# Layer-0 middle-tile attention: both head groups' transposes ahead of both value products, with a second staging buffer for the softmax weights

A Trainium2 kernel in raw Bass, reviewed for correctness before it was run.

## The reference

~~~python
import jax, jax.numpy as jnp
from jax import lax
import numpy as np
D_MODEL = 1024
BATCH = 1
SEQ = 256
DEPTH = 2
N_META = 16
N_A_LAYERS = DEPTH // 2
N_B_LAYERS = DEPTH - N_A_LAYERS
N_HEADS = 8
HEAD_DIM = D_MODEL // N_HEADS
N_KV_HEADS = 2
GROUP = N_HEADS // N_KV_HEADS
ROPE_THETA = 500000.0
IDX_HEADS = 4
IDX_DIM = 64
INDEX_TOPK = 256
Q_BLOCK = 128
PEER_HEADS = 8
PEER_QUERY_DIM = 256
PEER_HALF = PEER_QUERY_DIM // 2
N_KEYS = 128
N_EXPERTS = N_KEYS * N_KEYS
PEER_TOPK = 16
PEER_CHUNK = 128
RMS_EPS = 1e-6
A_Q = N_HEADS * HEAD_DIM
A_K = N_KV_HEADS * HEAD_DIM
A_V = N_KV_HEADS * HEAD_DIM
A_QI = IDX_HEADS * IDX_DIM
A_KI = IDX_DIM
A_WI = IDX_HEADS
A_COLS = A_Q + A_K + A_V + A_QI + A_KI + A_WI
A_SPLITS = [A_Q, A_Q + A_K, A_Q + A_K + A_V, A_Q + A_K + A_V + A_QI, A_Q + A_K + A_V + A_QI + A_KI]
kernel_name = "yoco_dsa_stickbreak_peer_meta"
def rms_norm(x, gain):
    xf = x.astype(jnp.float32)
    y = xf * lax.rsqrt(jnp.mean(xf * xf, axis=-1, keepdims=True) + RMS_EPS)
    return (y * gain.astype(jnp.float32)).astype(x.dtype)
def partial_rope(x, pos):
    d = x.shape[-1]
    r = d // 4
    half = r // 2
    inv = ROPE_THETA ** (-jnp.arange(half, dtype=jnp.float32) * 2.0 / r)
    ang = pos[:, None] * inv[None, :]
    cos = jnp.cos(ang)[None, :, None, :]
    sin = jnp.sin(ang)[None, :, None, :]
    xf = x.astype(jnp.float32)
    x1 = xf[..., :half]
    x2 = xf[..., half:r]
    out = jnp.concatenate([x1 * cos - x2 * sin, x2 * cos + x1 * sin, xf[..., r:]], axis=-1)
    return out.astype(x.dtype)
def to_blocks(a):
    b, t = a.shape[:2]
    a = a.reshape((b, t // Q_BLOCK, Q_BLOCK) + a.shape[2:])
    return jnp.moveaxis(a, 1, 0)
def from_blocks(a):
    a = jnp.moveaxis(a, 0, 1)
    return a.reshape((a.shape[0], a.shape[1] * a.shape[2]) + a.shape[3:])
def dsa_attention(hn, w_in, q_gain, k_gain, w_o, pos, topk):
    b, t, _ = hn.shape
    proj = hn @ w_in
    q, k, v, qi, ki, wi = jnp.split(proj, A_SPLITS, axis=-1)
    q = partial_rope(rms_norm(q.reshape(b, t, N_HEADS, HEAD_DIM), q_gain), pos)
    k = partial_rope(rms_norm(k.reshape(b, t, N_KV_HEADS, HEAD_DIM), k_gain), pos)
    v = v.reshape(b, t, N_KV_HEADS, HEAD_DIM)
    qi = partial_rope(qi.reshape(b, t, IDX_HEADS, IDX_DIM), pos) * (IDX_DIM ** -0.5)
    ki = partial_rope(ki.reshape(b, t, 1, IDX_DIM), pos)[:, :, 0]
    wi = wi * (IDX_HEADS ** -0.5)
    key_pos = jnp.arange(t)
    gather = jax.vmap(lambda a, i: a[i])
    def block(args):
        qb, qib, wib, t0 = args
        qpos = t0 + jnp.arange(Q_BLOCK)
        causal = key_pos[None, :] <= qpos[:, None]
        score = jnp.einsum('bqhd,bsd->bqhs', qib.astype(jnp.float32), ki.astype(jnp.float32))
        score = jnp.einsum('bqhs,bqh->bqs', jax.nn.relu(score), wib.astype(jnp.float32))
        score = jnp.where(causal[None], score, -jnp.inf)
        _, sel = lax.top_k(score, topk)
        valid = sel <= qpos[None, :, None]
        k_sel = gather(k, sel)
        v_sel = gather(v, sel)
        qg = qb.reshape(b, Q_BLOCK, N_KV_HEADS, GROUP, HEAD_DIM)
        logits = jnp.einsum('bqhgd,bqnhd->bqhgn', qg, k_sel).astype(jnp.float32) * (HEAD_DIM ** -0.5)
        logits = jnp.where(valid[:, :, None, None, :], logits, -jnp.inf)
        p = jax.nn.softmax(logits, axis=-1).astype(v.dtype)
        o = jnp.einsum('bqhgn,bqnhd->bqhgd', p, v_sel)
        return o.reshape(b, Q_BLOCK, N_HEADS * HEAD_DIM)
    starts = jnp.arange(t // Q_BLOCK) * Q_BLOCK
    o = lax.map(block, (to_blocks(q), to_blocks(qi), to_blocks(wi), starts))
    return from_blocks(o) @ w_o
def stick_breaking_attention(hn, w_q, w_o, k, v):
    b, t, _ = hn.shape
    q = (hn @ w_q).reshape(b, t, N_KV_HEADS, GROUP, HEAD_DIM)
    key_pos = jnp.arange(t)
    def block(args):
        qb, t0 = args
        qpos = t0 + jnp.arange(Q_BLOCK)
        causal = key_pos[None, :] < qpos[:, None]
        z = jnp.einsum('bqhgd,bshd->bhgqs', qb, k).astype(jnp.float32) * (HEAD_DIM ** -0.5)
        log_keep = jnp.where(causal, jax.nn.log_sigmoid(-z), 0.0)
        between = lax.cumsum(log_keep, axis=4, reverse=True) - log_keep
        a = jnp.where(causal, jnp.exp(jax.nn.log_sigmoid(z) + between), 0.0).astype(v.dtype)
        o = jnp.einsum('bhgqs,bshd->bqhgd', a, v)
        return o.reshape(b, Q_BLOCK, N_HEADS * HEAD_DIM)
    starts = jnp.arange(t // Q_BLOCK) * Q_BLOCK
    o = lax.map(block, (to_blocks(q), starts))
    return from_blocks(o) @ w_o
def peer_ffn(hn, w_q, subkeys, u, v):
    b, t, d = hn.shape
    n = b * t
    xt = hn.reshape(n, d)
    q = (xt @ w_q).reshape(n, PEER_HEADS, 2, PEER_HALF)
    s = jnp.einsum('nhcd,ckd->nhck', q, subkeys).astype(jnp.float32)
    s_top, i_top = lax.top_k(s, PEER_TOPK)
    cand = s_top[:, :, 0, :, None] + s_top[:, :, 1, None, :]
    cand_id = i_top[:, :, 0, :, None] * N_KEYS + i_top[:, :, 1, None, :]
    best, pick = lax.top_k(cand.reshape(n, PEER_HEADS, PEER_TOPK * PEER_TOPK), PEER_TOPK)
    ids = jnp.take_along_axis(cand_id.reshape(n, PEER_HEADS, PEER_TOPK * PEER_TOPK), pick, axis=-1)
    g = jax.nn.softmax(best, axis=-1).astype(hn.dtype)
    n_chunks = n // PEER_CHUNK
    def chunk(args):
        xc, ic, gc = args
        u_sel = u[ic]
        v_sel = v[ic]
        act = jax.nn.gelu(jnp.einsum('cd,ced->ce', xc, u_sel), approximate=False) * gc
        return jnp.einsum('ce,ced->cd', act, v_sel)
    out = lax.map(chunk, (xt.reshape(n_chunks, PEER_CHUNK, d),
                          ids.reshape(n_chunks, PEER_CHUNK, PEER_HEADS * PEER_TOPK),
                          g.reshape(n_chunks, PEER_CHUNK, PEER_HEADS * PEER_TOPK)))
    return out.reshape(b, t, d)
def setup_inputs(seed: int = 0) -> dict:
    key = jax.random.key(seed)
    ks = jax.random.split(key, 20)
    f32 = jnp.float32
    hd = N_HEADS * HEAD_DIM
    def nrm(k, shape, scale):
        return jax.random.normal(k, shape, f32) * scale
    def gain(k, shape):
        return 1.0 + 0.02 * jax.random.normal(k, shape, f32)
    return {
        "x": nrm(ks[0], (BATCH, SEQ, D_MODEL), 1.0),
        "meta_tokens": nrm(ks[1], (N_META, D_MODEL), 1.0),
        "a_norm": gain(ks[2], (N_A_LAYERS, D_MODEL)),
        "a_w_in": nrm(ks[3], (N_A_LAYERS, D_MODEL, A_COLS), D_MODEL ** -0.5),
        "a_q_norm": gain(ks[4], (N_A_LAYERS, HEAD_DIM)),
        "a_k_norm": gain(ks[5], (N_A_LAYERS, HEAD_DIM)),
        "a_w_o": nrm(ks[6], (N_A_LAYERS, hd, D_MODEL), hd ** -0.5),
        "kv_norm": gain(ks[7], (D_MODEL,)),
        "kv_w": nrm(ks[8], (D_MODEL, 2 * N_KV_HEADS * HEAD_DIM), D_MODEL ** -0.5),
        "b_norm": gain(ks[9], (N_B_LAYERS, D_MODEL)),
        "b_w_q": nrm(ks[10], (N_B_LAYERS, D_MODEL, hd), D_MODEL ** -0.5),
        "b_w_o": nrm(ks[11], (N_B_LAYERS, hd, D_MODEL), hd ** -0.5),
        "ffn_norm": gain(ks[12], (DEPTH, D_MODEL)),
        "peer_w_q": nrm(ks[13], (DEPTH, D_MODEL, PEER_HEADS * PEER_QUERY_DIM), D_MODEL ** -0.5),
        "peer_subkeys": nrm(ks[14], (DEPTH, 2, N_KEYS, PEER_HALF), PEER_HALF ** -0.5),
        "peer_u": nrm(ks[15], (DEPTH, N_EXPERTS, D_MODEL), D_MODEL ** -0.5),
        "peer_v": nrm(ks[16], (DEPTH, N_EXPERTS, D_MODEL), 0.1),
    }
def reference(x, meta_tokens, a_norm, a_w_in, a_q_norm, a_k_norm, a_w_o, kv_norm, kv_w,
              b_norm, b_w_q, b_w_o, ffn_norm, peer_w_q, peer_subkeys, peer_u, peer_v):
    b, s, d = x.shape
    t = s + N_META
    t_pad = -(-t // Q_BLOCK) * Q_BLOCK
    h = jnp.concatenate([jnp.broadcast_to(meta_tokens[None].astype(x.dtype), (b, N_META, d)), x], axis=1)
    h = jnp.pad(h, ((0, 0), (0, t_pad - t), (0, 0)))
    pos = jnp.arange(t_pad, dtype=jnp.float32)
    topk = min(INDEX_TOPK, s // 4)
    shared_k = None
    shared_v = None
    for layer in range(DEPTH):
        if layer < N_A_LAYERS:
            h = h + dsa_attention(rms_norm(h, a_norm[layer]), a_w_in[layer], a_q_norm[layer],
                                  a_k_norm[layer], a_w_o[layer], pos, topk)
        else:
            j = layer - N_A_LAYERS
            h = h + stick_breaking_attention(rms_norm(h, b_norm[j]), b_w_q[j], b_w_o[j], shared_k, shared_v)
        h = h + peer_ffn(rms_norm(h, ffn_norm[layer]), peer_w_q[layer], peer_subkeys[layer],
                         peer_u[layer], peer_v[layer])
        if layer == N_A_LAYERS - 1:
            kv = (rms_norm(h, kv_norm) @ kv_w).reshape(b, t_pad, 2 * N_KV_HEADS, HEAD_DIM)
            shared_k, shared_v = jnp.split(kv, 2, axis=2)
    return h[:, N_META:N_META + s]
_drawn_inputs = setup_inputs
def setup_inputs(seed=0):
    import zlib
    import numpy as np
    out = dict(_drawn_inputs(seed))
    spreads = {}
    factors = {'a_q_norm': 8.0, 'a_k_norm': 8.0, 'kv_norm': 4.544, 'b_norm': 8.0, 'ffn_norm': 5.525}
    for name, (base, spread) in spreads.items():
        noise = np.random.default_rng([zlib.crc32(name.encode()), seed]).standard_normal(out[name].shape)
        drawn = base * np.exp(spread * noise) if base else spread * noise
        out[name] = __import__('jax').numpy.asarray(drawn.astype(out[name].dtype))
    for name, factor in factors.items():
        out[name] = (out[name] * factor).astype(out[name].dtype)
    return out
~~~

## The kernel before

This version passed the check below.

Parts that the change does not touch are left out, as marked.

~~~python
from contextlib import ExitStack
import concourse.bass as bass
from concourse import mybir
F32 = mybir.dt.float32
U32 = mybir.dt.uint32
ALU = mybir.AluOpType
ACT = mybir.ActivationFunctionType
AX = mybir.AxisListType
P = 128
D = 1024
KC = D // P
META = 16
TILES = 3
NT = [META, P, P]
OFF = [0, META, META + P]
T = META + 2 * P
KEYS = [META, META + P, T]
HEADS = 8
KV = 2
GROUP = HEADS // KV
IDX_HEADS = 4
TOPK = 64
Q_COLS = HEADS * 128
A_COLS = 1860
EXPERTS = 16384
NKEYS = 128
SEL = 16
GT = 16
SCALE = 128.0 ** -0.5
IDX_SCALE = 1.0 / 16.0
EPS = 1e-6
NEG = -1.0e30
MASKED = -3.0e38
TAKEN = -3.4e38
TAKEN_BELOW = -3.2e38
WB = 6
XC = META + P
UP_STEPS = 15
# ... lines 39 to 45 left out
def build(nc, x, meta, a_norm, a_w_in, a_q_norm, a_k_norm, a_w_o, kv_norm, kv_w, b_norm, b_w_q, b_w_o,
# ... lines 47 to 49 left out
    with ExitStack() as ctx:
        def sb(name, cols, dt=F32, rows=P):
            return ctx.enter_context(nc.sbuf_tensor(name, [rows, cols], dt))
        def sem(name):
            return ctx.enter_context(nc.semaphore(name))
        bank = ctx.enter_context(nc.psum_tensor("banks", [P, 8, 512], F32))
# ... lines 56 to 68 left out
        QT = qt_t[:, :].rearrange("p (c g m) -> p c g m", c=2, m=P)
        QTw = qt_t[:, :].rearrange("p (c g h t) -> p c g h t", c=2, h=HEADS, t=GT)
        dg_t = sb("diagonals", 16 * P)
        DG = dg_t[:, :].rearrange("p (k m) -> p k m", m=P)
        l_t = sb("logits", GROUP * T)
        L = l_t[:, :].rearrange("p (h k) -> p h k", k=T)
        re_t = sb("index_scores_and_softplus", 2 * GROUP * T)
        r_t, e_t = re_t[:, 0:GROUP * T], re_t[:, GROUP * T:2 * GROUP * T]
        E4 = e_t.rearrange("p (h k) -> p h k", k=T)
        SC, WK = e_t[:, 0:T], e_t[:, T:2 * T]
# ... lines 79 to 83 left out
        PT = pt_t[:, :].rearrange("p (j m) -> p j m", m=512)
        TMP = pt_t[:, 0:1280]
# ... lines 86 to 88 left out
        PJ = {(1, "all"): qt_t[:, 0:1920], (0, "k"): qt_t[:, 1920:3840], (0, "q"): o_t[1][:, 0:Q_COLS],
              (2, "k"): re_t[:, 256:2176], (2, "q"): re_t[:, 256:2176]}
        PJ = {k: a.rearrange("p (b d) -> p b d", d=P) for k, a in PJ.items()}
        XR = sb("x_rows", D)
        XH = sb("x_norm", D)
        grow = [sb(f"ffn_gain_row{l}", D) for l in range(2)]
        V_t = sb("values", TILES * 256)
        V = V_t[:, :].rearrange("p (i d) -> p i d", d=256)
# ... lines 97 to 102 left out
        WI = WI_t[:, :].rearrange("p (i h) -> p i h", i=TILES)
        BIAS = sb("bias", T)
        BIAS0 = sb("bias_T0", META)
        LATER = sb("later", T + 1)
        rope_t = sb("rope", TILES * 48)
        RO = rope_t[:, :].rearrange("p (i c) -> p i c", c=48)
# ... lines 109 to 120 left out
        SELW = sb("select_wide", 240)
        SG = sb("select_group", P)
        XS = sb("select_tokens", P)
        QG = sb("group_queries_T", 2 * P)
# ... lines 125 to 135 left out
        OH = sb("one_hot", 2 * 256)
        id_f = sb("id_f", 3 * SEL)
        IDU = [sb(f"ids_u{p}", SEL, U32) for p in range(2)]
        IDV = [sb(f"ids_v{p}", SEL, U32) for p in range(2)]
        nb0 = sb("minus_best", 1)
        GE = sb("gate_exp", SEL)
        GS = sb("gate_sum", 2)
        GA = [sb(f"gates{p}", SEL) for p in range(2)]
        DOT = sb("dots", SEL)
        GL = sb("gelu", SEL)
        AV = sb("activations", SEL)
        SSQ = sb("sum_squares", 11)
        MS = sb("mean_squares", 11)
        RT = sb("roots", 11)
        RS = sb("rstd", 11)
# ... lines 151 to 191 left out
        s_PTp = sem("s_PTp")
        s_PT = sem("s_PT")
        s_PTd = sem("s_PTd")
        s_pv = sem("s_pv")
        s_oT = sem("s_oT")
        s_wo = sem("s_wo")
        s_res = sem("s_res")
# ... lines 199 to 208 left out
        s_IDV = sem("s_IDV")
        s_dots = sem("s_dots")
        s_gelu = sem("s_gelu")
        s_act = sem("s_act")
        s_DG = sem("s_DG")
        s_vused = sem("s_vused")
        s_fin = sem("s_fin")
        s_out = sem("s_out")
        s_dve = sem("s_dve")
        s_actc = sem("s_actc")
        s_carry = sem("s_carry")
        NORM = {("a", 1): 0, ("a", 0): 1, ("a", 2): 2, ("f0", 1): 3, ("f0", 0): 4, ("f0", 2): 5,
                ("b", 0): 6, ("b", 1): 7, ("f1", 1): 8, ("b", 2): 9, ("f1", 2): 10}
        XTC = [2, 4, 6, 8, 10, 12, 14, 18, 20, 24, 26]
        GAIN = {"a": 0, "kv": 1, "b": 2, "f0": 3, "f1": 4}
        PARTS = {(1, "all"): 1, (0, "k"): 2, (2, "k"): 3, (0, "q"): 4, (2, "q"): 5}
        WITH_Q = {(1, "all"): 1, (0, "q"): 2, (2, "q"): 3}
        WITH_K = {(1, "all"): 1, (0, "k"): 2, (2, "k"): 3}
        ATT = {(0, 1): 0, (0, 0): 1, (0, 2): 2, (1, 1): 3, (1, 2): 4}
        STEPS = {(0, 1): 0, (0, 2): 24, (1, 1): 48, (1, 2): 84}
        STREAM = ([("a_wo", m) for m in range(8)] + [("pq0", m) for m in range(16)]) * 2 + \
                 ([("kv", m) for m in range(4)] + [("b_wq", m) for m in range(8)] +
                  [("b_wo", m) for m in range(8)] + [("pq1", m) for m in range(16)]) * 2
        EV = [sum(k not in ("a_wo", "b_wo") for k, _ in STREAM[:b]) for b in range(len(STREAM) + 1)]
        WO_CHUNK = {(0, 1): 0, (0, 2): 2, (1, 1): 4, (1, 2): 6}
        PBANK = {(1, "all"): 0, (0, "k"): 6, (2, "k"): 6, (0, "q"): 4, (2, "q"): 6}
        KBANK = [4, 2, 6]
        def turn_bank(l, i, g, j):
            return 2 * g + j if (l, i) == (0, 1) else (0, 4, 5)[j]
        def pv_bank(l, i, g):
            return 4 + g if (l, i) == (0, 1) else 3
        def logit_banks(l, i, g):
            n, keys = NT[i], KEYS[i]
            if (l, i) == (0, 1):
                return bank[:n, 2 * g:2 * g + 2, :].rearrange("p b (t k) -> p (b t) k", k=256)[:, :, :keys]
            return bank[:n, 0:4, :keys]
        def logits_at(l, i, g):
            return R4 if (l, i, g) == (0, 1, 1) else L
        PTD = {(0, 1): 0, (0, 2): 2, (1, 1): 4, (1, 2): 6}
        LOOPED = (1, 2)
        FIN = {(0, 1): 1, (0, 0): 2, (0, 2): 3, (1, 1): 4, (1, 2): 5}
        HEAD_RANGE = {"all": (0, 10), "q": (0, 8), "k": (8, 10)}
        def first_block(l, i, kind):
            at = {"wo": 0, "pq": 8} if l == 0 else {"kv": 0, "bq": 4, "wo": 12, "pq": 20}
            return STEPS[l, i] + at[kind]
        def group_no(l, i, j):
            return {(0, 1): 0, (0, 0): 8, (0, 2): 9, (1, 1): 17, (1, 2): 25}[l, i] + j
        def group_at(i, j):
            return {1: 0, 0: 8, 2: 9}[i] + j
        ROUTE = 7
        def half_work(l, i, g, slots=(0, 0, 2, 4, 6, 7)):
            return [(k, name, l, i, g) for k, name in zip(slots, ("logits", "soft_a", "soft_b", "turn", "turned", "pv"))]
        def norm_work(k, kind, i):
            return [(k, "norm", kind, i), (k + 1, "xhT", kind, i), (k + 2, "xT", kind, i)]
        def blocks_work(name, what, blocks, slots):
            return [(k, name, *what, m) for m, k in zip(blocks, slots, strict=True)]
        def attention_b(i):
            wo = [("wo", (1, i)), ("pq", (1, i))]
            return {1: ((norm_work(0, "b", 0) if i == 1 else []) + norm_work(2, "b", i) +
                        blocks_work("kv", (i,), range(0, 4), (6, 9, 11, 13)) + blocks_work("bq", (i,), range(0, 1), (15,))),
                    2: blocks_work("bq", (i,), range(1, 8), (1, 3, 5, 7, 10, 12, 14)),
                    3: half_work(1, i, 0),
                    4: half_work(1, i, 1) + blocks_work(*wo[0], range(0, 4), (8, 10, 12, 14)) +
                       [(15, "res", 1, i, 0)],
                    5: (blocks_work(*wo[0], range(4, 8), (0, 2, 4, 6)) + [(7, "res", 1, i, 1)] +
                        norm_work(8, "f1", i) + blocks_work(*wo[1], range(0, 3), (11, 13, 15))),
                    6: blocks_work(*wo[1], range(3, 11), (0, 2, 4, 6, 9, 11, 13, 15)),
                    7: blocks_work(*wo[1], range(11, 16), (0, 1, 3, 5, 6))}
        wo_a, pq_a = ("wo", (0, 2)), ("pq", (0, 2))
        work = {(0, 1, 0): [(0, "project", 0, "q"), (ROUTE + 1, "project", 2, "q")],
                (0, 1, 1): [(1, "qk", 0, "q"), (2, "qkT", 0, "q"), (3, "qk_out", 0, "q"),
                            (4, "qk", 2, "q"), (6, "qkT", 2, "q"), (6, "qk_out", 2, "q")],
                (0, 1, 2): half_work(0, 0, 0, (0, 0, 0, 1, 1, 2)) + half_work(0, 0, 1, (3, 3, 3, 4, 4, 5)),
# ... lines 282 to 290 left out
        IN_ROW_BANKS = ("qkT", "logits")
        ORDER = [(0, 1), (0, 0), (0, 2), (1, 1), (1, 2)]
        GROUPS = [(l, i, j) for l, i in ORDER for j in range(8 if i else 1)]
        RING = 8
        STRIDE = 1
        def before(l, i, j):
            if not number(j):
                return l, i, j - 1
            n = group_no(l, i, j)
            return GROUPS[n - 1] if n else None
        def after(l, i, j):
            if not number(j):
                return l, i, j + 1
            n = group_no(l, i, j)
            return GROUPS[n + 1] if n + 1 < len(GROUPS) else None
        def number(n):
            return isinstance(n, int)
        def ends(l, i, j):
            return number(j) and j == (7 if i else 0)
        def walk(eng, step, chain=None, per=0):
            for l, i in ORDER:
# ... lines 312 to 424 left out
        def _(act):
            c = Chain(act, s_actc)
            A = act.activation
            def norm(kind, i):
# ... lines 429 to 435 left out
                elif i:
                    act.wait_ge(s_res, WO_CHUNK[0 if kind == "f0" else 1, i] + 2)
                A(XH[:n, :], hx[:n, i, :], ACT.Square, accum_out=SSQ[:n, k:k + 1]).then_inc(s_ssq, 1)
                act.wait_ge(s_ms, k + 1)
                A(RT[:n, k:k + 1], MS[:n, k:k + 1], ACT.Sqrt).then_inc(s_root, 1)
                act.wait_ge(s_rstd, k + 1)
                A(XH[:n, :], hx[:n, i, :], ACT.Copy, scale=RS[:n, k:k + 1]).then_inc(s_xh, 1)
            def project(i, part):
                n, b, pj = NT[i], PBANK[i, part], PJ[i, part]
                act.wait_ge(s_proj, PARTS[i, part])
                if part != "k":
                    ins = A(pj[:n, 0:8, :], bank[:n, b:b + 2, :].rearrange("p b (h d) -> p (b h) d", d=P), ACT.Copy)
                    b += 2
                if part != "q":
                    if i == 0:
                        ins = A(pj[:n, 14, 0:64], bank[:n, b + 1, 0:64], ACT.Copy)
                    else:
                        A(pj[:n, 12:15, :].rearrange("p b d -> p (b d)")[:, 0:320], bank[:n, b + 1, 0:320], ACT.Copy)
                        ins = A(WI[:n, i, :], bank[:n, b + 1, 320:324], ACT.Copy)
                ins.then_inc(s_pj, 1)
            def qk(i, part):
                n, h0, h1 = NT[i], *HEAD_RANGE[part]
                act.wait_ge(s_hms, PARTS[i, part])
                A(hs[:n, 20 + h0:20 + h1], hs[:n, h0:h1], ACT.Sqrt).then_inc(s_hroot, 1)
            def qk_out(i, part):
                n = NT[i]
                act.wait_ge(s_qkT, PARTS[i, part])
                src = bank[:, 0:2, :].rearrange("p b (h n) -> p (b h) n", n=n) if n == P else \
                    bank[:, 0, :8 * n].rearrange("p (h n) -> p h n", n=n)
                A(qT[i][:, :, :], src, ACT.Copy).then_inc(s_qk, 1)
            def select(i):
                n = NT[i]
                act.wait_ge(s_idx, i)
                A(R4[:n, :, :KEYS[i]], bank[:n, 0:4, :KEYS[i]], ACT.Relu, scale=IDX_SCALE).then_inc(s_relu, 1)
            def soft(l, i, g):
                n, keys, t = NT[i], KEYS[i], ATT[l, i]
                u = 2 * t + g
                act.wait_ge(s_e1, u + 1)
                if l == 0:
                    z = logits_at(l, i, g)[:n, :, :keys]
                    A(z, z, ACT.Exp).then_inc(s_e2, 1)
                else:
                    c.do(A(E4[:n, :, :keys], E4[:n, :, :keys], ACT.Exp, scale=-1.0))
                    A(E4[:n, :, :keys], E4[:n, :, :keys], ACT.Ln, bias=1.0).then_inc(s_e2, 1)
                    act.wait_ge(s_e3, u - 6 + 1)
                    A(L[:n, :, :keys], L[:n, :, :keys], ACT.Exp).then_inc(s_probb, 1)
            def turned(l, i, g):
                n, u = NT[i], 2 * ATT[l, i] + g
                act.wait_ge(s_PTp, u + 1)
                A(PT[:n, i, :GROUP * n], bank[:n, turn_bank(l, i, g, i), :GROUP * n], ACT.Copy).then_inc(s_PT, 1)
            def pv(l, i, g):
                n, u = NT[i], 2 * ATT[l, i] + g
                act.wait_ge(s_pv, u + 1)
                A(oT[i][:, GROUP * g:GROUP * (g + 1), :],
                  bank[:, pv_bank(l, i, g), :GROUP * n].rearrange("p (h n) -> p h n", n=n), ACT.Copy).then_inc(s_oT, 1)
            def copied(b, dst, src):
                act.wait_ge(s_wbu, b + 1)
                return A(dst, src, ACT.Copy)
            def pq(l, i, m):
                b = first_block(l, i, "pq") + m
                with_0 = l == 0 and i == 2
                g0, g1 = (8 if with_0 else group_at(i, 0)), group_at(i, 0) + 8
                w = GT * (g1 - g0)
                copied(b, QTw[:, m % 2, g0:g1, m // 2, :],
                       bank[:, 3 + EV[b] % 3, :w].rearrange("p (g t) -> p g t", t=GT)).then_inc(s_ev, 1)
            def kv(i, m):
                b = first_block(1, i, "kv") + m
                k = 3 + EV[b] % 3
                if m < 2:
                    a, w = (0, META + P) if i == 1 else (META + P, P)
                    copied(b, kT[:, m, a:a + w], bank[:, k, :w]).then_inc(s_ev, 1)
                else:
                    d = slice(P * (m - 2), P * (m - 1))
                    if i == 1:
                        copied(b, V[:META, 0, d], bank[:META, k, P:2 * P])
                    copied(b, V[:, i, d], bank[:, k, :P]).then_inc(s_ev, 1)
            def bq(i, m):
                b = first_block(1, i, "bq") + m
                copied(b, qT[i][:, m, :], bank[:, 3 + EV[b] % 3, :P]).then_inc(s_ev, 1)
            gap = {"norm": norm, "project": project, "qk": qk, "qk_out": qk_out, "soft_a": soft, "turned": turned,
                   "pv": pv, "pq": pq, "kv": kv, "bq": bq}
            act.wait_ge(s_const, 1)
            for i in (1, 0, 2):
                norm("a", i)
            project(1, "all")
            qk(1, "all")
            project(0, "k")
            qk_out(1, "all")
            qk(0, "k")
            select(1)
            for g in range(2):
                soft(0, 1, g)
            project(2, "k")
            for g in range(2):
                turned(0, 1, g)
                pv(0, 1, g)
            qk(2, "k")
            norm("f0", 1)
            select(2)
            for m in range(16):
                pq(0, 1, m)
            act.wait_ge(s_ev, 16)
            def route(l, i, j):
                n = group_no(l, i, j)
                first = number(n) and n == 0
                def carry():
                    if not number(n):
                        act.sem_inc(s_carry, 1)
                r = NORM[("f0", "f1")[l], i]
                nt = NT[i]
                g = group_at(i, j)
                if not first:
                    act.wait_ge(s_s, n)
                    carry()
                if number(j) and j == 0:
                    act.wait_ge(s_ev, EV[first_block(l, i or 2, "pq") + 16])
                A(QG[:, :].rearrange("p (c m) -> p c m", c=2), QT[:, :, bass.ds(g, 1), :].rearrange("p c o m -> p c (o m)"),
                  ACT.Copy).then_inc(s_QG, 1)
                if not first:
                    act.wait_ge(s_xr, n)
                    carry()
                A(XS[:nt, :].rearrange("p (h t) -> p h t", t=GT),
                  ident[:nt, bass.ds(16 * j, 16)].unsqueeze(1).broadcast_to([nt, HEADS, GT]),
                  ACT.Copy, scale=RS[:nt, r:r + 1]).then_inc(s_XS, 1)
                if not first:
                    act.wait_ge(s_IDU, n)
                act.wait_ge(s_s, n + 1)
                A(S0[:, :], bank[:, 2, 0:2 * P], ACT.Copy).then_inc(s_S, 1)
                act.wait_ge(s_best, n + 1)
                A(GE[:, :], best[:, :], ACT.Exp, bias=nb0[:, :], accum_out=GS[:, 0:1]).then_inc(s_gexp, 1)
            def step(l, i, j, par):
                n = group_no(l, i, j)
# ... lines 568 to 577 left out
                if not first:
                    act.wait_ge(s_DG, 16 * n)
                    carry()
                c.do(A(SG[:, :], SELW[:, bass.ds(112 - 16 * j, P)], ACT.Copy))
                act.wait_ge(s_act, n + 1)
                for k in range(16):
                    if not first and k % 4 == 0:
                        act.wait_ge(s_vused, 16 * (n - 1) + k + 4)
                    A(DG[:, k, :], SG[:, :], ACT.Copy, scale=AV[:, k:k + 1]).then_inc(s_DG, 1)
            route(*GROUPS[0])
            walk(act, step, c, 1)
        @block.vector
        def _(dve):
# ... lines 591 to 597 left out
            def inverse_root(dst, ms, root, tmp):
# ... lines 599 to 601 left out
                c.do(ts(tmp, tmp, -0.5, 1.5, ALU.mult, ALU.add))
                return tt(dst, dst, tmp, ALU.mult)
            def norm(kind, i):
                k, n = NORM[kind, i], NT[i]
# ... lines 606 to 625 left out
            def rotate(view, i, hd, at, heads):
# ... lines 627 to 636 left out
                tt(a, t[0], t[1], ALU.subtract)
                return tt(b, t[2], t[3], ALU.add)
            def project(i, part):
                n, b = NT[i], PBANK[i, part] + (2 if part == "all" else 0)
# ... lines 641 to 672 left out
                c.do(ins)
                rotate(qk, i, 16, 0, heads).then_inc(s_roped, 1)
            def k_out(i, part):
                n, b = NT[i], KBANK[i]
                dve.wait_ge(s_qkT, PARTS[i, part])
                if n == P:
                    dve.tensor_copy(kT[:, :, OFF[i]:OFF[i] + n], bank[:, b, 0:256].rearrange("p (h n) -> p h n", n=n))
                    dve.tensor_copy(qiT[i][:, :, :], bank[:, b, 256:512].rearrange("p (h n) -> p h n", n=n))
                    c.do(dve.tensor_copy(kiT[:, OFF[i]:OFF[i] + n], bank[:, b + 1, 0:n]))
                else:
                    src = bank[:, b, :3 * n].rearrange("p (h n) -> p h n", n=n)
                    dve.tensor_copy(kT[:, :, :n], src[:, 0:2, :])
                    c.do(dve.tensor_copy(kiT[:, :n], src[:, 2, :]))
                dve.sem_inc(s_qkd, 1)
            def later(i, strict):
                a = P + META - OFF[i] + strict
                return LATER[:NT[i], a:a + KEYS[i]]
            def select(i):
                n, keys = NT[i], KEYS[i]
                dve.wait_ge(s_relu, i)
                c.do(ts(SC[:n, :keys], R4[:n, 0, :keys], WI[:n, i, 0:1], None, ALU.mult))
                for h in range(1, IDX_HEADS):
                    c.do(stt(SC[:n, :keys], R4[:n, h, :keys], WI[:n, i, h:h + 1], SC[:n, :keys], ALU.mult, ALU.add))
                c.do(tt(SC[:n, :keys], SC[:n, :keys], later(i, 0), ALU.min))
                for r in range(TOPK // 8):
                    src, dst = (SC, WK) if r % 2 == 0 else (WK, SC)
                    c.do(dve.max(m8[:n, :], src[:n, :keys]))
                    c.do(dve.match_replace(dst[:n, :keys], m8[:n, :], src[:n, :keys], TAKEN))
                c.do(ts(BIAS[:n, :keys], dst[:n, :keys], TAKEN_BELOW, NEG, ALU.is_gt, ALU.mult))
                c.do(tt(BIAS[:n, :keys], BIAS[:n, :keys], later(i, 0), ALU.min))
            def turned(l, i, g):
                n, u = NT[i], 2 * ATT[l, i] + g
                if i:
                    dve.wait_ge(s_PTp, u + 1)
                    for j in range(i):
                        kn = NT[j]
                        ins = dve.tensor_copy(PT[:kn, j, :GROUP * n], bank[:kn, turn_bank(l, i, g, j), :GROUP * n])
                    ins.then_inc(s_PTd, 1)
            def soft_a(l, i, g):
                n, keys = NT[i], KEYS[i]
                u, r = 2 * ATT[l, i] + g, 12 * g
                z = logits_at(l, i, g)[:n, :, :keys]
                dve.wait_ge(s_logit, u + 1)
                if l == 0:
                    bias = BIAS[:n, :keys] if i else BIAS0[:n, :]
                    stt(z, logit_banks(l, i, g), SCALE, bias.unsqueeze(1).broadcast_to([n, GROUP, keys]),
                        ALU.mult, ALU.add).then_inc(s_zread, 1)
                    dve.wait_ge(s_zread, u + 1)
                    c.do(dve.reduce_max(red[:n, r:r + 4], z, AX.X))
                    tt(z, z, red[:n, r:r + 4].unsqueeze(2).broadcast_to([n, GROUP, keys]), ALU.subtract).then_inc(s_e1, 1)
                else:
                    ts(z, logit_banks(l, i, g), SCALE, None, ALU.mult).then_inc(s_zread, 1)
                    dve.wait_ge(s_zread, u + 1)
                    stt(E4[:n, :, :keys], z, -1.0, z, ALU.mult, ALU.max).then_inc(s_e1, 1)
            def soft_b(l, i, g):
                n, keys = NT[i], KEYS[i]
                u, r = 2 * ATT[l, i] + g, 12 * g
                z = logits_at(l, i, g)[:n, :, :keys]
                dve.wait_ge(s_e2, u + 1)
                if l == 0:
                    c.do(dve.reduce_sum(red[:n, r + 4:r + 8], z, AX.X))
                    c.do(dve.reciprocal(red[:n, r + 8:r + 12], red[:n, r + 4:r + 8]))
                    tt(z, z, red[:n, r + 8:r + 12].unsqueeze(2).broadcast_to([n, GROUP, keys]), ALU.mult).then_inc(s_prob, 1)
                    return
                e, cs = E4[:n, :, :keys], C4[:n, :, :keys]
                c.do(stt(e, z, 0.0, e, ALU.max, ALU.add))
                mask = later(i, 1).unsqueeze(1).broadcast_to([n, GROUP, keys])
                c.do(stt(e, mask, 0.0, e, ALU.is_gt, ALU.mult))
                for h in range(GROUP):
                    ins = dve.tensor_tensor_scan(C4[:n, h, 0:keys][:, ::-1], ones[:n, :].broadcast_to([n, keys]),
                                                 E4[:n, h, 0:keys][:, ::-1], 0.0, ALU.mult, ALU.add)
                c.do(ins)
                c.do(tt(z, z, cs, ALU.subtract))
# ... lines 746 to 873 left out
        def _(pe):
            mm = pe.matmul
            def put(dst, src):
                return pe.transpose(dst, src, ident[:src.shape[0], :src.shape[0]])
            pe.wait_ge(s_const, 1)
            pe.wait_ge(s_small, 96)
            put(bank[:, 0, 0:40], g_rows[:40, :])
            for m in range(4):
                put(bank[:, 1, P * m:P * m + P], sk_rows[:, m, :])
            mm(bank[:, 2, 0:240], XS[:GT, :], spread[:GT, :], start=True, stop=True).then_inc(s_tr, 1)
            def xht(kind, i):
                k, n = NORM[kind, i], NT[i]
                pe.wait_ge(s_xh, k + 1)
                for hf in range(2):
                    if k:
                        pe.wait_ge(s_xT, XTC[k - 1])
                    for m in range(4):
                        cc = 4 * hf + m
                        ins = put(bank[:, 4 + hf, m * n:m * n + n], XH[:n, P * cc:P * cc + P])
                    ins.then_inc(s_xhT, 1)
            def project(i, part):
# ... lines 895 to 906 left out
                for cc in range(KC):
# ... lines 908 to 911 left out
                    for m, (a, z) in enumerate(cols):
                        w = w_q[:, cc, a:z] if a < Q_COLS else w_r[:, cc, a - Q_COLS:z - Q_COLS]
                        ins = mm(bank[:n, b + m, :z - a], src[:, cc, o:o + n], w, start=cc == 0, stop=cc == KC - 1)
                ins.then_inc(s_proj, 1)
            def qk_t(i, part):
# ... lines 917 to 925 left out
                        ins = put(bank[:, KBANK[i] + a // 512, a % 512:a % 512 + n], pj[:n, b, :])
                ins.then_inc(s_qkT, 1)
                if part == "q":
                    pe.wait_ge(s_qk, WITH_Q[i, part])
            def select(i):
                n = NT[i]
                pe.wait_ge(s_qkd, WITH_K[i, "k"] if i == 2 else WITH_K[0, "k"])
                for h in range(IDX_HEADS):
                    r = slice(64 * (h % 2), 64 * (h % 2) + 64)
                    ins = mm(bank[:n, h, :KEYS[i]], qiT[i][r, h // 2, :], kiT[r, :KEYS[i]], start=True, stop=True)
                ins.then_inc(s_idx, 1)
            def logits(l, i, g):
                n, keys = NT[i], KEYS[i]
                if l == 1 and g == 0:
                    pe.wait_ge(s_ev, EV[first_block(1, i, "wo")])
                for h in range(GROUP):
                    ins = mm(logit_banks(l, i, g)[:, h, :], qT[i][:, GROUP * g + h, :], kT[:, g, :keys], start=True, stop=True)
                ins.then_inc(s_logit, 1)
            def turn(l, i, g):
                n, u = NT[i], 2 * ATT[l, i] + g
                if l == 0:
                    pe.wait_ge(s_prob, u + 1)
                else:
                    pe.wait_ge(s_probb, u - 6 + 1)
                for j in range(i + 1):
                    for h in range(GROUP):
                        ins = put(bank[:, turn_bank(l, i, g, j), h * n:h * n + n],
                                  logits_at(l, i, g)[:n, h, OFF[j]:OFF[j] + P])
                ins.then_inc(s_PTp, 1)
            def pv(l, i, g):
                n, u = NT[i], 2 * ATT[l, i] + g
                pe.wait_ge(s_PT, u + 1)
                if i:
                    pe.wait_ge(s_PTd, PTD[l, i] + g + 1)
                for j in range(i + 1):
                    kn = NT[j]
                    ins = mm(bank[:, pv_bank(l, i, g), :GROUP * n], V[:kn, j, P * g:P * g + P], PT[:kn, j, :GROUP * n],
                             start=j == 0, stop=j == i)
                ins.then_inc(s_pv, 1)
                pe.wait_ge(s_oT, u + 1)
            def weights(b):
                pe.wait_ge(s_wb[b % WB], 16 * (b // WB + 1))
                return wb[:, b % WB, :, :]
            def copies(b):
                e = EV[b]
                if e >= 3:
                    pe.wait_ge(s_ev, e - 2)
                return 3 + e % 3
            def wo(l, i, m):
                b = first_block(l, i, "wo") + m
                if (l, i) == (0, 2) and m == 4:
                    pe.wait_ge(s_res, WO_CHUNK[l, i] + 1)
                w = weights(b)
                d = slice(P * (m % 4), P * (m % 4) + P)
                for h in range(HEADS):
                    ins = mm(bank[:, 3 + 2 * (m // 4), d], oT[i][:, h, :], w[:, h, :], start=h == 0, stop=h == HEADS - 1)
                if (l, i) == (0, 2):
                    for h in range(HEADS):
                        ins = mm(bank[:META, 4, d], oT[0][:, h, :], w[:, h, :], start=h == 0, stop=h == HEADS - 1)
                ins.then_inc(s_wbu, 1)
                if m % 4 == 3:
                    pe.wait_ge(s_wbu, b + 1)
                    pe.sem_inc(s_wo, 1)
            def pq(l, i, m):
                o, w = (0, META + P) if (l, i) == (0, 2) else (META, P)
                if m == 0:
                    pe.wait_ge(s_xT, XTC[NORM[("f0", "f1")[l], i]])
                b = first_block(l, i, "pq") + m
                k, ws = copies(b), weights(b)
                for cc in range(KC):
                    ins = mm(bank[:, k, :w], ws[:, cc, :], xT[:, cc, o:o + w], start=cc == 0, stop=cc == KC - 1)
                ins.then_inc(s_wbu, 1)
            def kv(i, m):
                pe.wait_ge(s_xT, XTC[NORM["b", i]])
                o, w = (0, META + P) if i == 1 else (META, P)
                b = first_block(1, i, "kv") + m
                k, ws = copies(b), weights(b)
                if m < 2:
                    for cc in range(KC):
                        ins = mm(bank[:, k, :w], ws[:, cc, :], xT2[:, cc, o:o + w], start=cc == 0, stop=cc == KC - 1)
                else:
                    for cc in range(KC):
                        ins = mm(bank[:, k, :P], xT2[:, cc, META:META + P], ws[:, cc, :], start=cc == 0,
                                 stop=cc == KC - 1)
                    if i == 1:
                        for cc in range(KC):
                            ins = mm(bank[:META, k, P:2 * P], xT2[:, cc, 0:META], ws[:, cc, :], start=cc == 0,
                                     stop=cc == KC - 1)
                ins.then_inc(s_wbu, 1)
            def bq(i, m):
                b = first_block(1, i, "bq") + m
                k, ws = copies(b), weights(b)
                for cc in range(KC):
                    ins = mm(bank[:, k, :P], ws[:, cc, :], xT[:, cc, META:META + P], start=cc == 0, stop=cc == KC - 1)
                ins.then_inc(s_wbu, 1)
            gap = {"xhT": xht, "project": project, "qkT": qk_t, "logits": logits, "turn": turn, "pv": pv, "wo": wo,
                   "pq": pq, "kv": kv, "bq": bq}
            pe.wait_ge(s_setup, 1)
            xht("a", 1)
            project(1, "all")
            project(0, "k")
            qk_t(1, "all")
            pe.wait_ge(s_xT, XTC[2])
            qk_t(0, "k")
            pe.wait_ge(s_qk, 1)
            select(1)
            pe.wait_ge(s_relu, 1)
            for g in range(2):
                logits(0, 1, g)
            project(2, "k")
            for g in range(2):
                turn(0, 1, g)
                pv(0, 1, g)
            for m in range(4):
                wo(0, 1, m)
            qk_t(2, "k")
            for m in range(4, 8):
                wo(0, 1, m)
            select(2)
            xht("f0", 1)
            pe.wait_ge(s_relu, 2)
            for m in range(16):
                pq(0, 1, m)
            def route(l, i, j):
                n = group_no(l, i, j)
                nt = NT[i]
                pe.wait_ge(s_XS, n + 1)
                if not (number(n) and n == 0):
                    pe.wait_ge(s_xru, n)
                for m in range(2):
                    ins = mm(bank[:, m, :], XS[:nt, :], hx[:nt, i, 512 * m:512 * m + 512], start=True, stop=True)
                ins.then_inc(s_xr, 1)
                pe.wait_ge(s_QG, n + 1)
                if not (number(n) and n == 0):
                    pe.wait_ge(s_S, n)
                for h in range(2):
                    ins = mm(bank[:, 2, P * h:P * h + P], QG[:, P * h:P * h + P], skT[:, 2 * l + h, :],
                             start=True, stop=True)
                ins.then_inc(s_s, 1)
            def clear(l, i):
                if (l, i) != ORDER[0]:
                    pe.wait_ge(s_fin, FIN[l, i] - 1)
                else:
                    pe.wait_ge(s_pj, PARTS[2, "q"])
                for m in range(2):
                    mm(bank[:, 6 + m, :].rearrange("p (a b) -> p a b", b=P), zeros[:, :],
                       zeros[:, :].unsqueeze(1).broadcast_to([P, 4, P]), start=True, stop=False,
                       skip_group_check=True)
            def v_sum(n, k):
# ... lines 1075 to 1077 left out
                for m in range(2):
                    ins = mm(bank[:, 6 + m, :], DG[:, k, :], ring[:, slot, 512 * m:512 * m + 512],
                             start=False, stop=False, skip_group_check=True)
                ins.then_inc(s_vused, 1)
# ... lines 1082 to 1098 left out
_INS = ["x", "meta_tokens", "a_norm", "a_w_in", "a_q_norm", "a_k_norm", "a_w_o", "kv_norm", "kv_w", "b_norm",
        "b_w_q", "b_w_o", "ffn_norm", "peer_w_q", "peer_subkeys", "peer_u", "peer_v"]
def _rope_table():
# ... lines 1102 to 1104 left out
    for r in (32, 16):
        inv = np.float32(500000.0) ** (-np.arange(r // 2, dtype=np.float32) * np.float32(2.0) / np.float32(r))
        ang = pos[:, None] * inv[None, :].astype(np.float32)
        cols += [np.cos(ang), np.sin(ang)]
    return np.ascontiguousarray(np.concatenate(cols, axis=1).astype(np.float32))
def kernel(**inputs):
    import numpy as _np
# ... lines 1112 to 1116 left out
    for name in _INS + ["rope"]:
        a = _rope_table() if name == "rope" else _np.ascontiguousarray(inputs[name])
        arrays[f"in_{name}_dram"] = a
        args.append(nc.dram_tensor(f"in_{name}_dram", a.shape, _mybir.dt.from_np(a.dtype), kind="ExternalInput").ap())
    args.append(nc.dram_tensor("out_0_dram", (1, 2 * P, D), F32, kind="ExternalOutput").ap())
    build(nc, *args)
    r = _run(nc, [arrays], core_ids=[0])
    return r.results[0]["out_0_dram"]
~~~

## The change

For the first attention tile, `(l, i) == (0, 1)`, the change runs the two head groups as a pipeline: both weight transposes first, then both products with the values. TensorE no longer sits idle while group 0's weights are copied out of PSUM and its result is evacuated. Group 1's transposed weights go to the idle `XH` buffer, viewed as two 512-column slots, so that group 0's weights can stay in `PT`. The `s_oT` wait between the two products is dropped, because each product has its own PSUM bank.

~~~diff
--- before.py
+++ after.py
@@ -241,8 +241,10 @@
             n, keys = NT[i], KEYS[i]
             if (l, i) == (0, 1):
                 return bank[:n, 2 * g:2 * g + 2, :].rearrange("p b (t k) -> p (b t) k", k=256)[:, :, :keys]
             return bank[:n, 0:4, :keys]
+        def weights_at(l, i, g):
+            return XH[:, :].rearrange("p (j m) -> p j m", m=512) if (l, i, g) == (0, 1, 1) else PT
         def logits_at(l, i, g):
             return R4 if (l, i, g) == (0, 1, 1) else L
         PTD = {(0, 1): 0, (0, 2): 2, (1, 1): 4, (1, 2): 6}
         LOOPED = (1, 2)
@@ -481,9 +483,9 @@
                     A(L[:n, :, :keys], L[:n, :, :keys], ACT.Exp).then_inc(s_probb, 1)
             def turned(l, i, g):
                 n, u = NT[i], 2 * ATT[l, i] + g
                 act.wait_ge(s_PTp, u + 1)
-                A(PT[:n, i, :GROUP * n], bank[:n, turn_bank(l, i, g, i), :GROUP * n], ACT.Copy).then_inc(s_PT, 1)
+                A(weights_at(l, i, g)[:n, i, :GROUP * n], bank[:n, turn_bank(l, i, g, i), :GROUP * n], ACT.Copy).then_inc(s_PT, 1)
             def pv(l, i, g):
                 n, u = NT[i], 2 * ATT[l, i] + g
                 act.wait_ge(s_pv, u + 1)
                 A(oT[i][:, GROUP * g:GROUP * (g + 1), :],
@@ -527,8 +529,9 @@
                 soft(0, 1, g)
             project(2, "k")
             for g in range(2):
                 turned(0, 1, g)
+            for g in range(2):
                 pv(0, 1, g)
             qk(2, "k")
             norm("f0", 1)
             select(2)
@@ -705,9 +708,9 @@
                 if i:
                     dve.wait_ge(s_PTp, u + 1)
                     for j in range(i):
                         kn = NT[j]
-                        ins = dve.tensor_copy(PT[:kn, j, :GROUP * n], bank[:kn, turn_bank(l, i, g, j), :GROUP * n])
+                        ins = dve.tensor_copy(weights_at(l, i, g)[:kn, j, :GROUP * n], bank[:kn, turn_bank(l, i, g, j), :GROUP * n])
                     ins.then_inc(s_PTd, 1)
             def soft_a(l, i, g):
                 n, keys = NT[i], KEYS[i]
                 u, r = 2 * ATT[l, i] + g, 12 * g
@@ -958,12 +961,13 @@
                 if i:
                     pe.wait_ge(s_PTd, PTD[l, i] + g + 1)
                 for j in range(i + 1):
                     kn = NT[j]
-                    ins = mm(bank[:, pv_bank(l, i, g), :GROUP * n], V[:kn, j, P * g:P * g + P], PT[:kn, j, :GROUP * n],
+                    ins = mm(bank[:, pv_bank(l, i, g), :GROUP * n], V[:kn, j, P * g:P * g + P], weights_at(l, i, g)[:kn, j, :GROUP * n],
                              start=j == 0, stop=j == i)
                 ins.then_inc(s_pv, 1)
-                pe.wait_ge(s_oT, u + 1)
+                if (l, i, g) != (0, 1, 0):
+                    pe.wait_ge(s_oT, u + 1)
             def weights(b):
                 pe.wait_ge(s_wb[b % WB], 16 * (b // WB + 1))
                 return wb[:, b % WB, :, :]
             def copies(b):
@@ -1034,8 +1038,9 @@
                 logits(0, 1, g)
             project(2, "k")
             for g in range(2):
                 turn(0, 1, g)
+            for g in range(2):
                 pv(0, 1, g)
             for m in range(4):
                 wo(0, 1, m)
             qk_t(2, "k")
~~~

## The check

The check is the build for the chip, then a run in the instruction-level simulator with its race detector on. The run must end, and the outputs must be finite and agree with the reference within bounds. The ways it can end:

A. it passes
B. a data race: two accesses to the same memory (SBUF, PSUM or DRAM) that nothing orders, a PSUM bank conflict among them
C. a semaphore race: a wait that different increments can meet, or an increment or clear that is not ordered with a wait and can change what the wait sees
D. deadlock or hang: instructions wait on each other for ever, whether the build finds the cycle, the simulator stops, or the run times out
E. NaN or inf turns up in an output or on the way
F. wrong values: finite, but they differ from the reference by more than the check allows
G. a read of memory that was never written or still holds another tile's data, or an access out of bounds
H. the build refuses the kernel: no space, an operand or instruction that the hardware rules do not allow, or a check of the builder such as low-precision accumulation
I. the chip stops the program with an error

## The review, before the run

For `(0,1)` the engine orders are now:
- PE: turn 0, turn 1, pv 0, pv 1.
- ACT: turned 0, turned 1, pv 0, pv 1.
- DVE: its `turned` calls only change destination.

**`XH` as group 1's staging buffer (highest risk).**
- Earlier use: ACT writes it in `norm("a", ...)` and PE reads it in `xht`. PE executes `pe.wait_ge(s_xT, XTC[2])`, count 6, before `qk_t(0, "k")`, so the transposes of all three "a" norms have been read and drained by then. The new writers wait for `s_PTp` ≥ 2, which PE raises later.
- New writes: DVE fills rows 0–15 of slot 0, and ACT fills rows 0–127 of slot 1. These are disjoint columns. PE reads them after `s_PT` ≥ 2 and `s_PTd` ≥ `PTD[0,1]+1+1` = 2.
- Next overwrite: the Square in `norm("f0", 1)`. ACT reaches it only after its own `pv(0,1,1)`, which waits for `s_pv` ≥ 2, so PE has finished reading. The wait for `s_res` ≥ 2 in `norm` is a second guard.
- Shape: 1024 columns at `m=512` give two slots. `i` is 1, so `j` is 0 or 1. Every byte pv 1 reads has been written: `[:16, 0, :512]` and `[:128, 1, :512]`.

**`PT` and its alias `TMP`.**
- Group 0's weights now stay live until pv 0, which comes after turn 1. Only group 0 uses `PT` here, so group 1's copies cannot overwrite it.
- DVE scratch work for tile 2 uses `TMP = pt_t[:, 0:1280]`, and its schedule is not shown. Previously any overlapping scratch write after `turned(0,1,1)` had to follow pv 1's read of `PT`. Now it must follow pv 0's read, which is earlier on the same in-order PE. Whatever ordered the old version covers this one.

**PSUM banks.**
- Turn banks are 0,1 for group 0 and 2,3 for group 1; pv banks are 4 and 5.
- While PE writes 2,3, ACT and DVE read 1 and 0. While PE writes 4, they may read 3 and 2. While PE writes 5, ACT reads 4. No bank is shared.
- turn 1 overwrites group 1's logits in banks 2,3 only after `s_prob` ≥ 2, hence after `soft_a` has read them.
- `wo(0,1,0..3)` writes bank 3. ACT's read of it ended before `s_PT` = 2, which pv 1 waited for.
- `wo(0,1,4..7)` writes bank 5, and `xht("f0",1)` writes 4 and 5. Both follow the retained wait for `s_oT` ≥ 2, which covers both evacuations.
- `project(2,"k")` uses 6 and 7.

**Source of turn 1.** It reads `R4`, columns 0–1087 of `re_t`. `PJ[2,"k"]` uses blocks 8–14, from column 256+1024 = 1280 up, so there is no overlap. `select(2)` on ACT rewrites `R4` after `s_idx` ≥ 2, past turn 1 on PE.

**Semaphore counts.** `u` is 0 and 1. `s_PTp`, `s_PT`, `s_PTd`, `s_pv` and `s_oT` still rise once per group, each from one in-order engine, so later totals are unchanged. Two increments ahead of a wait for the first is already the pattern of `s_logit` and `s_prob`.

**Deadlock.** turn 1 needs `s_prob` = 2, which comes from DVE `soft_b` after ACT `soft`; neither needs a pv. ACT turned 1 needs only turn 1. pv 0 needs both turned 0 copies, and pv 1 needs both turned 1 copies. ACT's pv 0 and pv 1 then raise `s_oT` to 2. There is no cycle. ACT's loop was split to match PE's; leaving pv 0 before turned 1 there would also have progressed.

**Other tiles.** `weights_at` returns `PT` for everything except `(0,1,1)`, so `(0,0)`, `(0,2)` and layer 1 keep their code and their `s_oT` waits. `oT[1]` is read by `wo` only after both halves are written.

**Numerics.** The same products run over the same data, with the same start and stop flags per bank.

**Least trust.** The hidden DVE main order, and any alias of `XH` in the omitted declarations. `XH` is a separate `sb("x_norm", D)` allocation, and every visible use is accounted for.

Chances: A 92%, B 4%, C 0.5%, D 1.5%, E 0.3%, F 1%, G 0.3%, H 0.3%, I 0.1%.

Forecast: A

## The result

The version passed the check.

## Which parts matter

Each of these was run through the same check:

- the change without its part at lines 485 to 485 (from `A(PT[:n, i, :GROUP * n], bank[:n, turn_bank(l, i, g, i), :GROUP * n], `) of the kernel before: failed with a data race ("RaceCondition: Single-core race (core 0) / WRITE(weights_T) without proper synchronization with prior op WRITE(weights_T) which is Activation instruction #22, but this WRITE is only synchronized with Activation instructions through #19. / Prior Instruction I-4329 : ACT Activation wait:S[s_PTp]>=1 out=[dt.float32@weights_T_set+512:[[1536, 128], [1, 512]]] in=[dt.float32@banks_set+512:[[4096, 128], [1, 512]], 0, 1, 0] func=ActivationFunctionType.Copy  update:S[s_PT]++1")
- the change without its part at lines 962 to 965 (from `ins = mm(bank[:, pv_bank(l, i, g), :GROUP * n], V[:kn, j, P * g:P * g `) of the kernel before: gave wrong values ("output 0 (1, 256, 1024): relative error 8.194e-01 (under 2e-2 is asked for); farthest at (0, 101, 1007): -14.15877628326416 for 10.800673484802246")

## Why

The change has to keep three things true: group 0's weights stay intact until the first product reads them, group 1's product reads group 1's weights, and no PSUM bank is shared by two engines at once. The passing run and the two runs with a part left out bear directly on the first two.

**`PT` must not receive group 1.** With all turns first, PE raises `s_PTp` to 2 before `pv(0,1,0)` has read `PT`. Without a wait for `s_pv` ≥ 1 ahead of it, group 1's copy therefore needs its own destination.

The run without the ACT part left `PT[:n, i, :GROUP * n]` as the target for both groups, and it failed with a race. The tool names the earlier write as the copy that waits for `s_PTp` ≥ 1, from bank 1 into slot 1, which is `turned(0,1,0)`. It says the later write is "only synchronized with Activation instructions through #19".

Counting the visible activations gives #22 for `turned(0,1,0)` and #19 for `soft(0,1,1)`. Number 19 is how far `s_e2`, `s_prob` and `s_PTp` reach. The later write is not identified in the text. `turned(0,1,1)` is the only write to `weights_T` that differs from the passing version, so it is very likely the one.

So the first complaint is a write over an ACT write, very likely by ACT itself, and not PE's read against ACT's write. On that reading, program order on ACT did not count as ordering. Before the change, `pv(0,1,0)` stood between the two copies. ACT waited there for `s_pv` ≥ 1, and PE had first waited for `s_PT` ≥ 1, which closed that gap.

**The product must read where the copies went.** The run without the PE part restored `PT` as the operand for both groups and also restored the unconditional `s_oT` wait. It ended without a race report and with a relative error of 8.194e-01.

The order is legal there: `pv(0,1,1)` waits for `s_PT` ≥ 2 and `s_PTd` ≥ 2, and no visible write touches `PT` between group 0's copies and that read. The data are wrong, because group 0's weights multiply group 1's values. Writer and reader must therefore switch together through `weights_at`.

That run also shows that the restored `s_oT` wait does not hang with the new orders: `turn(0,1,1)` is already issued when PE waits.

**`XH` is free in this window.** PE passes `pe.wait_ge(s_xT, XTC[2])` before the attention, so the transposes of the earlier norms are drained. ACT reaches `norm("f0", 1)` only after its own `act.wait_ge(s_pv, u + 1)` for group 1. The passing run agrees. A write to `XH` placed between group 1's copies and that wait, without the `s_res` wait that `norm` also has, could overwrite weights still to be read (not run).

**Banks and the dropped wait.** Turns use banks 0,1 and 2,3, and products use 4 and 5. `pv(0,1,1)` keeps its wait for `s_oT` ≥ 2, which covers both evacuations before `wo` and `xht("f0", 1)` reuse 4 and 5.

The wait would have been fatal under another mix of orders. With PE's old order and the wait kept, PE sits in `pv(0,1,0)` waiting for `s_oT` ≥ 1, ahead of `turn(0,1,1)`. ACT, in its new order, sits in `turned(0,1,1)` waiting for `s_PTp` ≥ 2, ahead of `pv(0,1,0)`. Neither would move (not run).

**Not settled.** The DVE destination, each reordered loop and the `s_oT` exception were not removed one at a time. A DVE copy left on `PT` should race and leave slot 0 of `XH` stale (not run). What orders the `TMP` scratch against `PT` is in lines left out; only the pass speaks for it. No run shows a gain in time.

## On a chip

A simulator pass does not show a chip run, and no timing is shown. The Trainium skill's PSUM page says two engines on one bank and quadrant at once raise an error and spoil data. By the code, turns, copies and products here use different banks or are separated by semaphores, so no new exposure is visible.

## The review in hindsight

The forecast was right. The deciding steps were the `XH` lifetime, closed by `XTC[2]` on one side and ACT's `s_pv` wait on the other, and the remark that "Only group 0 uses `PT` here, so group 1's copies cannot overwrite it". The run without the ACT part shows that this condition carries the change.

Two small gaps remain. The review treated that overwrite only as a danger to pv 0's read. It did not say that two ACT copies in a row to one slot are themselves reported, which is very likely what the run met first.

On `TMP` it compared only scratch writes that come after `turned(0,1,1)`. A scratch write between the two DVE `turned` calls would come before DVE's own wait there for `s_PTp` ≥ 2, so in both versions it needs another wait that implies `pv(0,1,0)` has read `PT`; an early wait for `s_PTp` ≥ 2 no longer implies that. The relevant DVE lines are left out, the review named the hidden DVE order as its least trusted place, and the run passed.

## What to carry to other kernels

When a pipeline moves a second producer ahead of the first consumer, give the second its own buffer, check that buffer's other reads and writes on both sides of the window, and change every writer and the reader together. A missed writer showed up here as a race; the missed reader showed up only as wrong values, with no race reported. Check write after write on the same engine too: the race detector very likely did not accept ACT's program order here, and the semaphore wait that used to separate the two copies had moved.
